# A change to a kernel

A Trainium2 kernel in Tile for eight cores. Each change is traced through the code before it is run; then its result is given, and at the end why.

## The inputs

From the reference program:

~~~python
D_MODEL = 1024
BATCH = 1
SEQ = 512
DEPTH = 2
DEC_BATCH = 1
DEC_SEQ = 512
PAST_LEN = 128
N_MIXERS = 2
D_INNER = D_MODEL
HEAD_DIM = 64
N_HEADS = D_INNER // HEAD_DIM
DECAY_LORA = max(32, int(round(1.8 * D_MODEL ** 0.5 / 32)) * 32)
ICLR_LORA = max(32, int(round(1.8 * D_MODEL ** 0.5 / 32)) * 32)
N_SHIFT_MIX = 7
LNX_EPS = 64e-5
RMS_EPS = 1e-6
GRID_W = 64
WIN_ROWS = 8
WIN_COLS = 16
Q_COL_BLOCK = 16
KEY_COL_SPAN = Q_COL_BLOCK + WIN_COLS
NEG_INF = -1e30
kernel_name = 'hybrid_rwkv7_natten2d_gated_encoder'
_drawn_inputs = setup_float32
def setup_float32(seed: int = 0) -> dict:
    key = jax.random.key(0)
    ks = jax.random.split(key, 32)
    f32 = jnp.float32
    nrm = lambda kk, shape, scale: jax.random.normal(kk, shape, f32) * scale
    na = (DEPTH + 1) // 2
    nb = DEPTH // 2
    E, D = D_INNER, D_MODEL
    return {
        'x_prompt': nrm(ks[0], (BATCH, SEQ, D), 1.0),
        'x_sample': nrm(ks[1], (DEC_BATCH, DEC_SEQ, D), 1.0),
        'pre_norm_g': 1.0 + nrm(ks[2], (DEPTH, D), 0.05),
        'post_norm_g': 1.0 + nrm(ks[3], (DEPTH, D), 0.05),
        'rk_mu': jax.random.uniform(ks[4], (na, N_SHIFT_MIX, D), f32),
        'rk_w_r': nrm(ks[5], (na, D, E), D ** -0.5),
        'rk_w_k': nrm(ks[6], (na, D, E), D ** -0.5),
        'rk_w_v': nrm(ks[7], (na, D, E), D ** -0.5),
        'rk_w_z': nrm(ks[8], (na, D, E), D ** -0.5),
        'rk_w0': jax.random.uniform(ks[9], (na, 2, E), f32, minval=-6.5, maxval=-1.5),
        'rk_w1': nrm(ks[10], (na, 2, D, DECAY_LORA), D ** -0.5),
        'rk_w2': nrm(ks[11], (na, 2, DECAY_LORA, E), 0.1 * DECAY_LORA ** -0.5),
        'rk_a0': nrm(ks[12], (na, 2, E), 0.1),
        'rk_a1': nrm(ks[13], (na, 2, D, ICLR_LORA), D ** -0.5),
        'rk_a2': nrm(ks[14], (na, 2, ICLR_LORA, E), 0.1 * ICLR_LORA ** -0.5),
        'rk_k_k': 0.85 + nrm(ks[15], (na, E), 0.05),
        'rk_k_a': 1.0 + nrm(ks[16], (na, E), 0.05),
        'rk_r_k': nrm(ks[17], (na, N_HEADS, HEAD_DIM), 0.1),
        'rk_lnx_w': 1.0 + nrm(ks[18], (na, E), 0.05),
        'rk_lnx_b': nrm(ks[19], (na, E), 0.02),
        'rk_w_o': nrm(ks[20], (na, E, D), E ** -0.5),
        'na_w_in': nrm(ks[21], (nb, D, 4 * E), D ** -0.5),
        'na_b_in': nrm(ks[22], (nb, 4 * E), 0.02),
        'na_rpb': nrm(ks[23], (nb, N_HEADS, 2 * WIN_ROWS - 1, 2 * WIN_COLS - 1), 0.1),
        'na_w_o': nrm(ks[24], (nb, E, D), E ** -0.5),
        'na_b_o': nrm(ks[25], (nb, D), 0.02),
    }
def setup_float32(seed=0):
    import zlib
    import numpy as np
    out = dict(_drawn_inputs(seed))
    spreads = {}
    factors = {'rk_w1': 8.0, 'rk_w2': 8.0}
    for name, (base, spread) in spreads.items():
        noise = np.random.default_rng([zlib.crc32(name.encode()), seed]).standard_normal(out[name].shape)
        drawn = base * np.exp(spread * noise) if base else spread * noise
        out[name] = __import__('jax').numpy.asarray(drawn.astype(out[name].dtype))
    for name, factor in factors.items():
        out[name] = (out[name] * factor).astype(out[name].dtype)
    return out
def setup_inputs():
    return {k: jnp.asarray(v).astype(jnp.bfloat16) for k, v in setup_float32(0).items()}
~~~

## The kernel

This version passes the check below. Parts that the changes do not touch are left out, as marked.

~~~python
import numpy as np
import ml_dtypes
from concourse import mybir
import concourse.bass as bass
from concourse.libnrt import PhysicalAddress, get_dma_mask_from_physical, logical_to_physical_core_id
from concourse.kernels.custom_comms.operand import DstId, remote_transfer
AF = mybir.ActivationFunctionType
OP = mybir.AluOpType
AX = mybir.AxisListType
bf = mybir.dt.bfloat16
f32 = mybir.dt.float32
RG = [list(range(8))]
KAP = float(np.exp(-0.5))
ALL = ("core_a", "core_b", "hbm")
def input_shard_spec():
    return {
        "rk_w0": (None, None, ALL),
        "rk_w2": (None, None, None, ALL),
        "rk_a0": (None, None, ALL),
        "rk_a2": (None, None, None, ALL),
        "rk_k_k": (None, ALL),
        "rk_k_a": (None, ALL),
# ... lines 23 to 27 left out
def _consts():
# ... lines 29 to 45 left out
    cols = [ident, i2, up_s, up_i, lo_s, lo_i, lo_s, up_s, oneb, flip, cen, blk, shift, hal]
    c = np.concatenate(cols, axis=1)
    reset = np.tile((np.arange(1024) % 64 != 0).astype(np.float64)[None, :], (128, 1))
    neg = np.zeros((128, 4, 8, 32))
    for slot, n in enumerate((3, 2, 1, 0)):
# ... lines 51 to 55 left out
        neg[:, slot] = np.tile(m[::-1], (8, 1))[:, None, :]
# ... lines 57 to 66 left out
def kernel(tc, ins, outs):
    nc = tc.nc
    PE, POOL = nc.tensor, nc.gpsimd
    cnt = [0.0, 0.0]
    def fsz(ap):
        n = 1
        for v in ap.shape[1:]:
            n *= v
        return n
    class Counted:
        def __init__(self, eng, idx, fix, rate):
            self.e, self.i, self.f, self.r = eng, idx, fix, rate
        def __getattr__(self, nm):
            fn = getattr(self.e, nm)
            def call(*a, **k):
                o = a[1] if nm == "tensor_reduce" else a[0]
                n = fsz(o)
                r = self.r
                if nm in ("tensor_scalar",):
                    r = r / 3
                if nm == "tensor_tensor_scan":
                    r = r * 2
                cnt[self.i] += self.f + n * r
                return fn(*a, **k)
            return call
    ACT = Counted(nc.scalar, 0, 60, 1 / 1.2)
    DVE = Counted(nc.vector, 1, 66, 1 / 0.96)
# ... lines 94 to 98 left out
    pad_d = nc.dram_tensor("rpb_pad", [2, 15, 64], bf)
    def evac(out, in_, n=None):
        n = fsz(in_)
        ca, cd = 60 + n / 1.2, 70 + n / 0.96
        if cnt[0] + ca <= cnt[1] + cd:
            return ACT.copy(out, in_)
        return DVE.tensor_copy(out, in_)
    def evac16(out, in_):
        n = fsz(in_)
        ca, cd = 60 + n / 1.2, 66 + n / 1.92
        if cnt[0] + ca <= cnt[1] + cd:
            return ACT.copy(out, in_)
        cnt[1] -= n / 1.92
        return DVE.tensor_copy(out, in_)
    def rebalance():
        cnt[0] = cnt[1] = 0.0
    from contextlib import ExitStack
    es = ExitStack()
    with es:
        wp = es.enter_context(tc.tile_pool(name="wp", bufs=1))
        pp = es.enter_context(tc.tile_pool(name="pp", bufs=1))
        ps = es.enter_context(tc.tile_pool(name="ps", bufs=8, space=bass.MemoryType.PSUM))
        def bank():
            return ps.tile([128, 512], f32, name="bank", tag="bank")
        def bank16():
            return ps.tile([128, 1024], bf, name="bank16", tag="bank")
        KEEP = ("x", "XT", "V", "CC")
        def T(shape, dt_, name):
            nb = int(np.prod(shape[1:])) * (4 if dt_ == f32 else 2)
            if nb == 2048 and name not in KEEP:
                return pp.tile(shape, dt_, name=name, tag="K2", bufs=26)
            if nb == 1024 and name != "RST" and dt_ == bf:
                return pp.tile(shape, dt_, name=name, tag="K1", bufs=8)
            if nb == 4096:
                return pp.tile(shape, dt_, name=name, tag="K4", bufs=16)
            return pp.tile(shape, dt_, name=name)
# ... lines 135 to 140 left out
        CC = T([128, c_np.shape[1]], bf, "CC")
# ... lines 142 to 147 left out
        VEC = T([128, 128], bf, "VEC")
        VEC2 = T([128, 128], bf, "VEC2")
        nc.scalar.dma_start(out=CC[:], in_=c_d[:, :])
        nh = T([128, 16], f32, "nh")
# ... lines 152 to 157 left out
        def after(i, *deps):
            for d_ in deps:
                tc.add_manual_dep(i.ins, d_.ins.name, mybir.DependencyInfo(mybir.DependencyClass.Sync, mybir.DependencyReason.DATA), reason="order")
            return i
        def rsqrt(out, in_, e):
            lg = T([128, out.shape[-1]], f32, "lg")
            ACT.activation(lg[:], in_, AF.Ln, bias=eps[:, e:e + 1])
            ACT.activation(out, lg[:], AF.Exp, scale=-0.5)
        def keep_warm(n, dep):
            b = bank()
            for i in range(n):
                m = PE.matmul(b[:], lhsT=I128, rhs=CC[:, 0:512], start=True, stop=True)
                if i == 0:
                    after(m, dep)
# ... lines 172 to 184 left out
        ):
            n = ap.shape[0]
            if nm == "lnw":
                NV = r0
# ... lines 189 to 199 left out
        def wload(name, ap, after=None, ng=2, cols=False):
            t = wp.tile([128, 8, 1024], bf, name=name, tag="W", bufs=4)
            v = ap.rearrange("(k p) n -> p k n", p=128)
            for g in range(ng):
                n_ = 8 // ng
                if cols:
                    cl = slice(1024 // ng * g, 1024 // ng * (g + 1))
                    i = nc.sync.dma_start(out=t[:, :, cl], in_=v[:, :, cl])
                else:
                    i = nc.sync.dma_start(out=t[:, n_ * g:n_ * g + n_, :], in_=v[:, n_ * g:n_ * g + n_, :])
                if after is not None:
                    tc.add_manual_dep(i.ins, after[g * len(after) // ng].ins.name, mybir.DependencyInfo(mybir.DependencyClass.Sync, mybir.DependencyReason.DATA), reason="pace the loads")
            return t
# ... lines 213 to 215 left out
        RST = T([128, 512], bf, "RST")
        nc.sync.dma_start(out=RST[:], in_=reset_d[:, 0:512])
        Wk = wload("Wk", ins["rk_w_k"][0], cols=True)
        I128 = CC[:, 0:128]
        I2 = CC[:, 128:192]
        mask_xm = [CC[:, 192:320], CC[:, 320:448]]
        mask_l = [CC[:, 448:512], CC[:, 512:576]]
        ONEB = CC[:, 576:578]
        FLIP = CC[:, 578:706]
        CEN = CC[:, 706:834]
        BLK = CC[:, 834:962]
        SHIFT = CC[:, 962:1090]
        HAL = CC[0:4, 1090:1218]
        x = T([128, 1024], bf, "x")
        scr = T([128, 1024], bf, "scr")
        def rstd(src, n, nparts, name):
            ss = T([128, 1], f32, name + "_ss")
            rs = T([128, 1], f32, name + "_rs")
            ACT.activation(scr[0:nparts, 0:n], src, AF.Square, accum_out=ss[0:nparts, :])
            DVE.tensor_scalar(ss[0:nparts, :], ss[0:nparts, :], 1.0 / 1024, 1e-6, OP.mult, OP.add)
            POOL.tensor_tensor(rs[0:nparts, :], ss[0:nparts, :], nh[0:nparts, 0:1], OP.pow)
            return rs
# ... lines 238 to 244 left out
        DVE.tensor_scalar(ss0[:], ss0[:], 1.0 / 1024, 1e-6, OP.mult, OP.add)
        POOL.tensor_tensor(rs0[:], ss0[:], nh[:, 0:2], OP.pow)
        DG = T([128, 2, 128], bf, "DG")
        DS = T([128, 2, 128], bf, "DS")
        DH = T([4, 128], bf, "DH")
        for j in range(2):
            DVE.tensor_scalar(DG[:, j, :], I128, rs0[:, j:j + 1], sel[:, j:j + 1], OP.mult, OP.mult)
        for j in range(2):
            DVE.tensor_scalar(DS[:, j, :], SHIFT, rs0[:, j:j + 1], sel[:, j:j + 1], OP.mult, OP.mult)
        DVE.tensor_scalar(ssh[:], ssh[:], 1.0 / 1024, 1e-6, OP.mult, OP.add)
        POOL.tensor_tensor(rsh[:], ssh[:], nh[0:4, 0:1], OP.pow)
        DVE.tensor_scalar(DH[:], HAL, rsh[:], sel[0:4, 2:3], OP.mult, OP.mult)
        wb = bank()
        for i in range(7):
            PE.matmul(wb[:], lhsT=I128, rhs=CC[:, 0:512], start=True, stop=True)
        vps = bank16()
        PE.transpose(vps[:, 0:NV], VEC[0:NV, :], I128[0:NV, 0:NV])
        VT = T([128, 128], f32, "VT")
        DVE.tensor_copy(VT[:, 0:NV], vps[:, 0:NV])
        muT = VT[:, offs["mu"]:offs["mu"] + 56].rearrange("p (j k) -> p j k", k=8)
        hw0 = T([128, 4], f32, "hw0")
        DVE.tensor_scalar(hw0[:], VT[:, offs["w0"]:offs["w0"] + 4], 0.5, None, OP.mult)
        ka2 = T([128, 2], f32, "ka2")
        DVE.tensor_scalar(ka2[:, 0:1], VT[:, offs["ka"]:offs["ka"] + 1], 0.5, None, OP.mult)
        DVE.tensor_scalar(ka2[:, 1:2], VT[:, offs["ka"]:offs["ka"] + 1], -0.5, 1.0, OP.mult, OP.add)
        W1M = T([128, 8, 4, 64], bf, "W1M")
        for j in (0, 2, 1, 3):
            POOL.tensor_tensor(W1M[:, :, j, :], W1S[:, :, j, :], muT[:, 3 + j, :].unsqueeze(2).to_broadcast([128, 8, 64]), OP.mult)
        XT = T([128, 8, 128], bf, "XT")
        XX = T([128, 8, 128], bf, "XX")
# ... lines 275 to 287 left out
        for t_, b_ in ((XT, b1), (XX, bx)):
# ... lines 289 to 291 left out
        def coll(out, in_, **kw):
            with tc.collective(replica_groups=RG, shared_outs=[out], sems=1) as cc:
                inc = cc.remote_dma_broadcast_einops(out, in_, remote_sem=cc.sems[0], **kw)
                cc.wait_inc(cc.sems[0], inc, acquire=[out])
        def a2a(out, in_):
            coll(out[:], in_[:], rearrange="R p S f -> S p R f")
        vps2 = bank16()
        PE.transpose(vps2[:, 0:NV2], VEC2[0:NV2, :], I128[0:NV2, 0:NV2])
        DVE.tensor_copy(VT[:, NV:NV + NV2], vps2[:, 0:NV2])
        HB = T([128, 256], bf, "HB")
        HID = T([128, 8, 256], bf, "HID")
# ... lines 303 to 309 left out
        he = ACT.copy(HB[:, 128:256], hb[:, 128:256])
        coll(HID[:], HB[:], repeat="R p f -> S p R f")
        def lerp(j, na):
            t = T([128, 8, 128], bf, f"xl{j}")
            for k in range(na):
                ACT.activation(t[:, k, :], XX[:, k, :], AF.Copy, scale=muT[:, j, k:k + 1])
            if na < 8:
                DVE.tensor_tensor(t[:, na:], XX[:, na:], muT[:, j, na:].unsqueeze(2).to_broadcast([128, 8 - na, 128]), OP.mult)
            for k in (slice(0, 4), slice(4, 8)):
                DVE.tensor_tensor(t[:, k], t[:, k], XT[:, k], OP.add)
            return t
        def proj_fm(src, W, col0, out, post=None, mid=None, dep=None):
            for g in range(2):
                b = bank()
                for c in range(4):
                    cc_ = g * 4 + c
                    for k in range(8):
                        m_ = PE.matmul(b[:, c * 128:(c + 1) * 128], lhsT=W[:, k, col0 + cc_ * 128:col0 + (cc_ + 1) * 128], rhs=src[:, k, :], start=(k == 0), stop=(k == 7))
                        if dep is not None and g == 0 and c == 0 and k == 0:
                            after(m_, dep)
                o = out[:, g * 4:(g + 1) * 4, :]
                bi = b[:].rearrange("p (c t) -> p c t", c=4)
                if post is None:
                    last = evac(o, bi, 512)
                else:
                    last = post(g, o, bi)
                if mid is not None and g == 0:
                    mid()
            return last
        kS = T([128, 8, 128], bf, "kS")
        rS = T([128, 8, 128], bf, "rS")
        vS = T([128, 8, 128], bf, "vS")
        KT = T([128, 8, 128], bf, "KT")
        RT = T([128, 8, 128], bf, "RT")
        V = T([128, 8, 128], bf, "V")
        xk = lerp(1, 4)
        def proj_r(dep):
            def mid():
                kkn2(0)
                kkn2(1)
            def post(g, o, bi):
                return ACT.copy(o, bi)
            proj_fm(xr, Wr, 0, rS, post=post, mid=mid, dep=dep)
            a2a(RT, rS)
        def proj_v():
            for g in range(2):
                b = bank()
                for k in range(8):
                    PE.matmul(b[:], lhsT=xv[:, k, :], rhs=Wv[:, k, g * 512:(g + 1) * 512], start=(k == 0), stop=(k == 7))
                evac(vS[:, g * 4:(g + 1) * 4, :], b[:].rearrange("p (c t) -> p c t", c=4), 512)
            a2a(V, vS)
        zlast = [None]
        def silu_fm(src, W, col0, out, bias=None):
            def post(g, o, bi):
                zc = T([128, 4, 128], bf, f"zc{g}")
                th = T([128, 4, 128], bf, f"zth{g}")
                if bias is None:
                    ACT.activation(th[:], bi, AF.Tanh, scale=0.5)
                    ACT.copy(zc[:], bi)
                else:
                    DVE.tensor_tensor(zc[:], bi, bias[:, g * 4:(g + 1) * 4].unsqueeze(2).to_broadcast([128, 4, 128]), OP.add)
                    ACT.activation(th[:], zc[:], AF.Tanh, scale=0.5)
                DVE.tensor_scalar(th[:], th[:], 0.5, 0.5, OP.mult, OP.add)
                zlast[0] = DVE.tensor_tensor(o, th[:], zc[:], OP.mult)
            proj_fm(src, W, col0, out, post)
        KTf = KT[:].rearrange("p r t -> p (r t)")
        RTf = RT[:].rearrange("p r t -> p (r t)")
        v8 = lambda t: t.rearrange("p (c t) -> p c t", t=128)
        v3 = lambda t: t.rearrange("p (c t) -> p c t", t=64)
        AR = [T([128, 8, 2, 128], bf, f"AR{d}") for d in range(2)]
        BF_ = [T([128, 1024], bf, f"BF{d}") for d in range(2)]
        KF = [T([128, 1024], bf, f"KF{d}") for d in range(2)]
        PC = [T([128, 16], f32, f"PC{d}") for d in range(2)]
        KD = [T([128, 1024], bf, f"KD{d}") for d in range(2)]
        Er = [T([128, 1024], bf, f"Er{d}") for d in range(2)]
        Ea = [T([128, 1024], bf, f"Ea{d}") for d in range(2)]
        Eb = [T([128, 1024], bf, f"Eb{d}") for d in range(2)]
        ah = [T([128, 1024], bf, f"ah{d}") for d in range(2)]
        half = [slice(0, 512), slice(512, 1024)]
# ... lines 389 to 394 left out
        POOL.memset(zt[:], 0.0)
        XI, BM, LM, Z, KTk, GT, HS, FT, WA = ([None, None] for _ in range(9))
        for d in range(2):
            XI[d] = T([128, 2, 8, 2, 64], bf, f"XI{d}")
            BM[d] = T([128, 2, 8, 2, 64], bf, f"BM{d}")
            for h in range(2):
                POOL.tensor_copy(XI[d][:, h, :, 1, :], I2.unsqueeze(1).to_broadcast([128, 8, 64]))
        sg, sc = {}, {}
        lexp = [None]
        def dec_tanh(d, g):
            b = bank()
            PE.matmul(b[:], lhsT=W2S[64 * d:64 * d + 64, 0, :], rhs=HID[64 * d:64 * d + 64, g * 4:(g + 1) * 4, 0:128], start=True, stop=True)
            sg[d, g] = T([128, 512], f32, f"sg{d}{g}")
            ACT.activation(sg[d, g][:], b[:], AF.Tanh, bias=hw0[:, d:d + 1], scale=0.5)
        def dec_ah(d, g):
            b = bank()
            PE.matmul(b[:], lhsT=W2S[64 * d:64 * d + 64, 1, :], rhs=HID[64 * d:64 * d + 64, g * 4:(g + 1) * 4, 128:256], start=True, stop=True)
            ACT.activation(ah[d][:, half[g]], b[:], AF.Tanh, bias=hw0[:, 2 + d:3 + d], scale=0.5)
        def dec_scan(d, g):
            s_ = sg[d, g]
            DVE.tensor_scalar(s_[:], s_[:], 0.5, 0.5, OP.mult, OP.add)
            c_ = sc[d, g] = T([128, 512], f32, f"sc{d}{g}")
            if d == 0:
                DVE.tensor_tensor_scan(c_[:, ::-1], RST[:, 0:512], s_[:, ::-1], 0.0, OP.mult, OP.add)
            else:
                DVE.tensor_tensor_scan(c_[:], RST[:, 0:512], s_[:], 0.0, OP.mult, OP.add)
        def dec_exp(d, g):
            c_ = v3(sc[d, g][:])
            src = c_[:, :, 1:64] if d == 0 else c_[:, :, 0:63]
            o = slice(0, 63) if d == 0 else slice(1, 64)
            cs = slice(g * 8, (g + 1) * 8)
            ACT.activation(v3(Eb[d][:])[:, cs, o], src, AF.Exp, scale=-KAP)
            lexp[0] = ACT.activation(v3(Ea[d][:])[:, cs, :], c_, AF.Exp, scale=KAP)
        def dec_exp2(d, g):
            c_ = v3(sc[d, g][:])
            src = c_[:, :, 1:64] if d == 0 else c_[:, :, 0:63]
            o = slice(0, 63) if d == 0 else slice(1, 64)
            cs = slice(g * 8, (g + 1) * 8)
            ACT.activation(v3(Er[d][:])[:, cs, o], src, AF.Exp, scale=KAP)
            ACT.activation(PC[d][:, cs], c_[:, :, 0 if d == 0 else 63], AF.Exp, scale=-KAP)
        KKN = T([128, 1024], bf, "KKN")
        k2 = T([128, 1024], bf, "k2")
        kkv = T([128, 1024], bf, "kkv")
        ssn = T([128, 16], f32, "ssn")
        rnf = T([128, 16], f32, "rnf")
        def kkn(g):
            hf_ = half[g]
            kv = DVE.tensor_scalar(kkv[:, hf_], KTf[:, hf_], VT[:, offs["kk"]:offs["kk"] + 1], -1.0, OP.mult, OP.mult)
            DVE.tensor_tensor(k2[:, hf_], kkv[:, hf_], kkv[:, hf_], OP.mult)
            ssb = bank()
            for r in range(4):
                sm = PE.matmul(ssb[:, r * 2:r * 2 + 2], lhsT=k2[:, g * 512 + r * 128:g * 512 + (r + 1) * 128], rhs=ONEB, start=True, stop=True)
            g8 = slice(g * 8, (g + 1) * 8)
            DVE.tensor_scalar(ssn[:, g8], ssb[:, 0:8], 1e-24, None, OP.max)
            POOL.tensor_tensor(rnf[:, g8], ssn[:, g8], nh[:, 0:8], OP.pow)
            return kv, sm
        def kkn2(g):
            hf_ = half[g]
            g8 = slice(g * 8, (g + 1) * 8)
            rb = T([128, 8, 64], bf, f"rb{g}")
            DVE.tensor_copy(rb[:], rnf[:, g8].unsqueeze(2).to_broadcast([128, 8, 64]))
            b = bank()
            for r4 in range(4):
                PE.matmul(b[:, r4 * 128:(r4 + 1) * 128], lhsT=rb[:, r4 * 2:r4 * 2 + 2, :].rearrange("p h k -> p (h k)"), rhs=I128, start=True, stop=True)
            DVE.tensor_tensor(KKN[:, hf_], kkv[:, hf_], b[:], OP.mult)
        def dec_ab(d, g):
            hf_ = half[g]
            cs = slice(g * 8, (g + 1) * 8)
            DVE.tensor_tensor(AR[d][:, 4 * g:4 * g + 4, 0, :], v8(KKN[:, hf_]), v8(Ea[d][:, hf_]), OP.mult)
            kt = T([128, 512], bf, f"kt{d}")
            POOL.tensor_scalar(kt[:], ah[d][:, hf_], ka2[:, 0:1], ka2[:, 1:2], OP.mult, OP.add)
            at = T([128, 512], bf, f"at{d}")
            DVE.tensor_scalar(at[:], ah[d][:, hf_], -0.5, -0.5, OP.mult, OP.add)
            DVE.tensor_tensor(at[:], at[:], KKN[:, hf_], OP.mult)
            DVE.tensor_tensor(BF_[d][:, hf_], at[:], Eb[d][:, hf_], OP.mult)
            POOL.tensor_tensor(KD[d][:, hf_], KTf[:, hf_], kt[:], OP.mult)
            POOL.tensor_tensor(KF[d][:, hf_], KD[d][:, hf_], Eb[d][:, hf_], OP.mult)
        dg = [(d, g) for g in range(2) for d in range(2)]
        def dec_mid():
            for d, g in dg:
                dec_tanh(d, g)
        ke = proj_fm(xk, Wk, 0, kS, mid=dec_mid)
        a2a(KT, kS)
        xr = lerp(0, 0)
        xv = lerp(2, 0)
        for d, g in dg:
            dec_ah(d, g)
        for d, g in dg[:2]:
            dec_scan(d, g)
            dec_exp(d, g)
        kv0 = kkn(0)
        kv1 = kkn(1)
        Wr = wload("Wr", ins["rk_w_r"][0], after=[he, kv0[0]], ng=2, cols=True)
        for d, g in dg[2:]:
            dec_scan(d, g)
            dec_exp(d, g)
        Wv = wload("Wv", ins["rk_w_v"][0], after=[kv1[0], lexp[0]], ng=4)
        proj_r(kv1[1])
        for g in range(2):
            for d in range(2):
                dec_ab(d, g)
        proj_v()
        for d, g in dg:
            dec_exp2(d, g)
            DVE.tensor_tensor(AR[d][:, 4 * g:4 * g + 4, 1, :], v8(RTf[:, half[g]]), v8(Er[d][:, half[g]]), OP.mult)
        L0 = [None, None]
        rebalance()
        def feat1(d):
            L0[d] = T([128, 2, 8, 64], bf, f"L0{d}")
            bs = [bank(), bank()]
            for c in range(16):
                for h in range(2):
                    hp_ = slice(64 * h, 64 * h + 64)
                    r, b_ = c // 2, c % 2
                    PE.matmul(bs[h][64 * b_:64 * b_ + 64, r * 64:(r + 1) * 64], lhsT=AR[d][hp_, r, 0, 64 * b_:64 * b_ + 64], rhs=BF_[d][hp_, c * 64:(c + 1) * 64], start=True, stop=True)
            for h in range(2):
                DVE.tensor_tensor(L0[d][:, h, :, :], bs[h][:].rearrange("p (r x) -> p r x", r=8), mask_l[d].unsqueeze(1).to_broadcast([128, 8, 64]), OP.mult)
        def feat2(d, lh, post):
            for g in range(2):
                bs = [bank(), bank()]
                for c8 in range(8):
                    c = g * 8 + c8
                    r4, b_ = c8 // 2, c8 % 2
                    for h in range(2):
                        hp_ = slice(64 * h, 64 * h + 64)
                        PE.matmul(bs[h][64 * b_:64 * b_ + 64, r4 * 128:(r4 + 1) * 128], lhsT=lh[hp_, c * 64:(c + 1) * 64], rhs=ARc(d, c // 2, b_, hp_), start=True, stop=True)
                for h in range(2):
                    post(d, g, h, bs[h][:].rearrange("p (r x t) -> p r x t", r=4, x=2))
        def post_xm(d, g, h, b4):
            r_ = slice(4 * g, 4 * g + 4)
            bc = lambda m: m.unsqueeze(1).to_broadcast([128, 4, 64])
            DVE.tensor_tensor(XI[d][:, h, r_, 0, :], b4[:, :, 0, :], bc(mask_xm[d][:, 0:64]), OP.mult)
            ACT.copy(BM[d][:, h, r_, 1, :], b4[:, :, 1, :])
            POOL.tensor_tensor(BM[d][:, h, r_, 1, :], BM[d][:, h, r_, 1, :], bc(mask_xm[d][:, 64:128]), OP.mult)
        def post_lm(d, g, h, b4):
            r_ = slice(4 * g, 4 * g + 4)
            o = LM[d][:, h, r_, :, :]
            evac(o, b4)
            of = o.rearrange("p r x t -> p r (x t)")
            POOL.tensor_tensor(of, of, mask_xm[d].unsqueeze(1).to_broadcast([128, 4, 128]), OP.mult)
        def fill_tok(d):
            Z[d] = T([128, 2, 8, 2, 64], bf, f"Z{d}")
            KTk[d] = T([128, 8, 128], bf, f"KTk{d}")
            for src, dst in ((lambda r: AR[d][:, r, 0, :], Z[d][:, :, :, 0, :].rearrange("p h r k -> p r h k")),
                             (lambda r: BF_[d][:, r * 128:(r + 1) * 128], BM[d][:, :, :, 0, :].rearrange("p h r k -> p r h k")),
                             (lambda r: KF[d][:, r * 128:(r + 1) * 128], KTk[d][:].rearrange("p r (h k) -> p r h k", h=2))):
                t_ = bank16()
                for r in range(8):
                    PE.transpose(t_[:, r * 128:(r + 1) * 128], src(r), I128)
                evac(dst, t_[:].rearrange("p (r h k) -> p r h k", r=8, h=2))
        def fill_lm(d):
            LM[d] = T([128, 2, 8, 2, 64], bf, f"LM{d}")
            feat2(d, KF[d], post_lm)
        VF = T([128, 8, 128], bf, "VF")
        VC = T([128, 8, 128], bf, "VC")
        def fill_v():
            t_ = bank16()
            for r in range(8):
                PE.transpose(t_[:, r * 128:(r + 1) * 128], V[:, r, :], I128)
            for g in range(2):
                evac(VF[:, 4 * g:4 * g + 4, :], t_[:, g * 512:(g + 1) * 512].rearrange("p (r t) -> p r t", r=4))
            for g in range(2):
                b = bank()
                for r4 in range(4):
                    PE.matmul(b[:, r4 * 128:(r4 + 1) * 128], lhsT=VF[:, 4 * g + r4, :], rhs=CEN, start=True, stop=True)
                evac(VC[:, 4 * g:4 * g + 4, :], b[:].rearrange("p (r t) -> p r t", r=4))
        def fill_lv(d):
            for g in range(2):
                bs = [bank(), bank()]
                for h in range(2):
                    for r4 in range(4):
                        r = g * 4 + r4
                        for q in range(2):
                            qs = slice(64 * q, 64 * q + 64)
                            PE.matmul(bs[q][qs, (h * 4 + r4) * 64:(h * 4 + r4 + 1) * 64], lhsT=LM[d][qs, h, r, 0, :], rhs=VC[qs, r, h * 64:(h + 1) * 64], start=True, stop=True)
                for q in range(2):
                    qs = slice(64 * q, 64 * q + 64)
                    evac(Z[d][qs, :, g * 4:(g + 1) * 4, 1, :], bs[q][qs, :].rearrange("p (h r v) -> p h r v", h=2, r=4))
        ZG = T([128, 8, 128], bf, "ZG")
        for d in range(2):
            feat1(d)
            feat2(d, BF_[d], post_xm)
        XQ = [XI[0], XI[1]]
        lve = [None]
        L = [L0[0], L0[1]]
        qss = [slice(0, 64), slice(64, 128)]
        def level(d, lvl):
            XQd, Ld = XQ[d], L[d]
            XQn = T([128, 2, 8, 2, 64], bf, f"XQ{d}_{lvl % 2}")
            Ln = T([128, 2, 8, 64], bf, f"L{d}_{lvl % 2}") if lvl < 5 else None
            full = lvl < 4
            if lvl < 5:
                bs = [bank(), bank()]
                for r in range(8):
                    for s in range(2):
                        for q in range(2):
                            PE.matmul(bs[q][64 * s:64 * s + 64, r * 64:(r + 1) * 64], lhsT=XQd[qss[q], s, r, 0, :], rhs=Ld[qss[q], s, r, :], start=True, stop=True)
                for q in range(2):
                    lve[0] = evac(Ln[:, q, :, :], bs[q][:].rearrange("p (r t) -> p r t", r=8))
            if full:
                for g in range(2):
                    bs = [bank(), bank()]
                    r_ = slice(4 * g, 4 * g + 4)
                    for s in range(2):
                        os_ = qss[s]
                        for q in range(2):
                            PE.matmul(bs[q][os_, :].rearrange("p (r x t) -> p r x t", r=4, x=2)[:, :, 0, :], lhsT=zt[qss[q], 0:64], rhs=XQd[qss[q], s, r_, 0, :], start=True, stop=False)
                        for q in range(2):
                            PE.matmul(bs[q][os_, :].rearrange("p (r x t) -> p r x t", r=4, x=2)[:, :, 1, :], lhsT=I2[qss[q], :], rhs=XQd[qss[q], s, r_, 1, :], start=False, stop=False)
                    for r4 in range(4):
                        for s in range(2):
                            for q in range(2):
                                PE.matmul(bs[q][qss[s], r4 * 128:(r4 + 1) * 128], lhsT=Ld[qss[q], s, g * 4 + r4, :], rhs=XQd[qss[q], s, g * 4 + r4, :, :], start=False, stop=(r4 == 3))
                    for q in range(2):
                        evac(XQn[:, q, r_, :, :], bs[q][:].rearrange("p (r x t) -> p r x t", r=4, x=2))
# ... lines 610 to 623 left out
        def load_bias():
            BIAS = T([128, 2, 4, 256], bf, "BIAS")
            NEG = T([128, 4, 256], bf, "NEG")
            nc.sync.dma_start(out=NEG[:], in_=neg_d[:, :].rearrange("p (n k) -> p n k", n=4))
            RP = T([30, 64], bf, "RP")
# ... lines 629 to 631 left out
            B1 = [pp.tile([16, 4, 15, 32], bf, name=f"B1_{h}", tag="K4", bufs=16) for h in range(2)]
# ... lines 633 to 639 left out
        def bonus():
# ... lines 641 to 645 left out
            for g in range(2):
                bb = bank()
                PE.matmul(bb[:], lhsT=BLK, rhs=rk1[:, g * 512:(g + 1) * 512], start=True, stop=True)
                g4 = slice(4 * g, 4 * g + 4)
                DVE.tensor_tensor(bVT[:, g4, :], bb[:].rearrange("p (r t) -> p r t", r=4), VF[:, g4, :], OP.mult)
                DVE.tensor_scalar(bVT[:, g4, :], bVT[:, g4, :], VT[:, offs["lnb"]:offs["lnb"] + 1], None, OP.add)
            return bVT
        fills = {0: fill_tok, 1: fill_lm, 3: fill_lv}
        for lvl in range(6):
# ... lines 655 to 658 left out
                if lvl in fills:
                    fills[lvl](d)
            if lvl == 0:
                Wz = wload("Wz", ins["rk_w_z"][0], after=[lve[0]])
            if lvl == 2:
                Wo = wload("Wo", ins["rk_w_o"][0], after=[lve[0]])
                BIAS, NEG = load_bias()
            if lvl == 3:
                for d in range(2):
                    GT[d] = T([128, 2, 8, 128], bf, f"GT{d}")
                    POOL.memset(GT[d][:], 0.0)
                bVT = bonus()
            if lvl == 4:
                silu_fm(XT, Wz, 0, ZG)
                after(nc.scalar.preload_act_table_set("natural_log_exp_and_others"), zlast[0])
        Wq = wload("Wq", ins["na_w_in"][0][:, 0:1024], after=[lve[0]])
        Wk2 = wload("Wk2", ins["na_w_in"][0][:, 1024:2048])
        Wv2 = wload("Wv2", ins["na_w_in"][0][:, 2048:3072])
        gpB = T([128, 2, 1024], bf, "gpB")
        boB = T([128, 1024], bf, "boB")
        nc.sync.dma_start(out=gpB[:], in_=ins["post_norm_g"][:, :].partition_broadcast(128))
        nc.sync.dma_start(out=boB[:], in_=ins["na_b_o"][0].partition_broadcast(128))
        for d in range(2):
            WA[d] = T([128, 2, 8, 2, 64], bf, f"WA{d}")
            for h in range(2):
                for g in range(2):
                    bs = [bank(), bank()]
                    for r4 in range(4):
                        r = g * 4 + r4
                        for q in range(2):
                            PE.matmul(bs[q][qss[q], r4 * 128:(r4 + 1) * 128], lhsT=XQ[d][qss[q], h, r, 1, :], rhs=Z[d][qss[q], h, r, :, :], start=True, stop=True)
                    for q in range(2):
                        evac(WA[d][qss[q], h, g * 4:(g + 1) * 4, :, :], bs[q][qss[q], :].rearrange("p (r x t) -> p r x t", r=4, x=2))
        for d in range(2):
            HS[d] = T([128, 2, 8, 64], bf, f"HS{d}")
            FT[d] = T([128, 2, 8, 64], bf, f"FT{d}")
            for g in range(2):
                r_ = slice(4 * g, 4 * g + 4)
                bs = [bank(), bank()]
                for h in range(2):
                    for q in range(2):
                        PE.matmul(bs[q][qss[h], :].rearrange("p (r x t) -> p r x t", r=4, x=2)[:, :, 1, :], lhsT=zt[qss[q], 0:64], rhs=I2[qss[q], :].unsqueeze(1).to_broadcast([64, 4, 64]), start=True, stop=False)
                    for q in range(2):
                        PE.matmul(bs[q][qss[h], :].rearrange("p (r x t) -> p r x t", r=4, x=2)[:, :, 0, :], lhsT=I2[qss[q], :], rhs=I2[qss[q], :].unsqueeze(1).to_broadcast([64, 4, 64]), start=False, stop=False)
                for r4 in range(4):
                    r = 4 * g + r4
# ... lines 705 to 723 left out
        for t_, src, j in ((xt_, xp, 0), (x, xs, 1)):
# ... lines 725 to 728 left out
        yb = [[ps.tile([128, 256], f32, name=f"yb{i}{h}", tag="bank") for h in range(2)] for i in range(2)]
# ... lines 730 to 746 left out
        SS = [[None] * 8, [None] * 8]
        def ch(c, s):
            return s * 4 + c // 2, c % 2
        def y1(c):
            for s in range(2):
                r, b_ = ch(c, s)
                for h in range(2):
                    hs_ = slice(64 * h, 64 * h + 64)
                    yi, yj = rpos[r]
                    o = yb[yi][h][64 * b_:64 * b_ + 64, yj * 64:(yj + 1) * 64]
                    ds_ = [d for d in range(2) if (c if d == 0 else 7 - c) > 0]
                    for i, d in enumerate(ds_):
                        st = c if d == 0 else 7 - c
                        PE.matmul(o, lhsT=FT[d][hs_, b_, r, :], rhs=SS[d][st][hs_, s, :], start=False, stop=(c in (0, 2, 5, 7) and s == 1 and i == len(ds_) - 1))
        OS = T([128, 8, 128], bf, "OS")
        OR = T([128, 8, 128], bf, "OR")
        def gnorm(i):
            y2s = T([128, 2, 4, 64], f32, f"y2s{i}")
            sq = T([128, 8], f32, f"sq{i}")
            rsd = T([128, 8], f32, f"rsd{i}")
            for h in range(2):
                sqi = ACT.activation(y2s[:, h], yb[i][h][:].rearrange("p (r v) -> p r v", v=64), AF.Square, scale=0.125)
            DVE.tensor_reduce(sq[:], y2s[:].rearrange("p h r v -> p (h r) v"), AX.X, OP.add)
            rsqrt(rsd[:], sq[:], 1)
            return (rsd,)
        def gn_scale(i, rsd):
            Yn = T([128, 4, 2, 64], bf, f"Yn{i}")
            for h in range(2):
                yi = DVE.tensor_tensor(Yn[:, :, h, :], yb[i][h][:].rearrange("p (r v) -> p r v", v=64), rsd[:, 4 * h:4 * h + 4].unsqueeze(2).to_broadcast([128, 4, 64]), OP.mult)
            return Yn, yi
        def gn_turn(Yn):
            tb = ps.tile([128, 512], bf, name="gtb", tag="bank")
            for j in range(4):
                ti = PE.transpose(tb[:, j * 128:(j + 1) * 128], Yn[:, j].rearrange("p h v -> p (h v)"), I128)
            return tb, ti
        def gn_out(i, s, tb):
            rs_ = slice(4 * s + 1, 4 * s + 3) if i == 0 else slice(4 * s, 4 * s + 4, 3)
            return DVE.scalar_tensor_tensor(OS[:, rs_, :], tb[:, s * 256:(s + 1) * 256].rearrange("p (r t) -> p r t", r=2), VT[:, offs["lnw"]:offs["lnw"] + 1], bVT[:, rs_, :], OP.mult, OP.add)
# ... lines 785 to 823 left out
        def inv_rms(ss, name):
            lg = T([128, 1], f32, name + "_lg")
            be = T([128, 1], f32, name + "_be")
            rs = T([128, 1], f32, name + "_rs")
            def first():
                DVE.tensor_scalar(be[:], ss[:, 0:1], 1e-6, None, OP.add)
            def second():
                ACT.activation(lg[:], ss[:, 1:2], AF.Ln, bias=be[:])
                ACT.activation(rs[:], lg[:], AF.Exp, scale=-0.5)
                return rs
            return first, second
        def outproj(src, W, layer, xin, xout, bias=None, nwarm=0):
            bs = [bank(), bank()]
            if bias is not None:
# ... lines 838 to 882 left out
        vlast = [None]
        def addb(i, scale=None):
            def post(g, o, bi):
                bb = binT[:, i * 8 + g * 4:i * 8 + (g + 1) * 4].unsqueeze(2).to_broadcast([128, 4, 128])
                vlast[0] = DVE.tensor_tensor(o, bi, bb, OP.add)
            return post
        QR, KR, VR = (T([128, 8, 128], bf, n) for n in ("QR", "KR", "VR"))
        after(nc.scalar.preload_act_table_set("exp_and_others"), xte1)
        QP = T([128, 2, 4, 128], bf, "QP")
# ... lines 892 to 899 left out
        FO = wp.tile([128, 8, 1024], bf, name="FO", tag="W", bufs=4)
# ... lines 901 to 905 left out
        VP = [T([128, 4, 8, 32], bf, f"VP{s}") for s in range(2)]
# ... lines 907 to 911 left out
        P = [T([128, 4, 256], bf, f"P{u}") for u in range(4)]
        PT = [T([128, 4, 2, 128], bf, f"PT{u}") for u in range(4)]
        VB = [T([128, 4, 2, 128], bf, f"VB{s}") for s in range(2)]
# ... lines 915 to 933 left out
        def exps(u):
            for sl in range(4):
                ACT.activation(P[u][:, sl, :], sb[u][sl // 2][:, (sl % 2) * 256:(sl % 2) * 256 + 256], AF.Exp, bias=mx[u][:, sl:sl + 1], accum_out=sme[u][:, sl:sl + 1])
        def cp(e, out, in_):
            return DVE.tensor_copy(out, in_) if e == "D" else ACT.copy(out, in_)
        def probs(u, eng):
            pb = bank16()
            for sl in range(4):
                if sl % 2 == 0:
                    DVE.reciprocal(rc[u][:, sl:sl + 2], sme[u][:, sl:sl + 2])
                (POOL if sl == 3 and u < 2 else DVE).tensor_scalar(P[u][:, sl, :], P[u][:, sl, :], rc[u][:, sl:sl + 1], None, OP.mult)
                for j in range(2):
                    smm = PE.transpose(pb[:, (sl * 2 + j) * 128:(sl * 2 + j + 1) * 128], P[u][:, sl, j * 128:(j + 1) * 128], I128)
            for g in range(2):
                cp(eng[g], PT[u][:, 2 * g:2 * g + 2], pb[:, 512 * g:512 * g + 512].rearrange("p (n j v) -> p n j v", n=2, j=2))
            return smm
        def values(s, eng):
            vb = bank16()
            for n in range(4):
                for j in range(2):
                    PE.transpose(vb[:, (n * 2 + j) * 128:(n * 2 + j + 1) * 128], VP[s][:, n, 4 * j:4 * j + 4, :].rearrange("p a b -> p (a b)"), I128)
            for g in range(2):
                cp(eng[g], VB[s][:, 2 * g:2 * g + 2], vb[:, 512 * g:512 * g + 512].rearrange("p (n j v) -> p n j v", n=2, j=2))
        OT = T([128, 8, 2, 64], bf, "OT")
        O4 = OT[:].rearrange("p r a (n c) -> p n (r a) c", n=4)
        def mix(s):
            ob = bank()
            for n in range(4):
                for h in range(2):
                    hs_ = slice(64 * h, 64 * h + 64)
                    for j in range(2):
                        om = PE.matmul(ob[hs_, n * 128:(n + 1) * 128], lhsT=VB[s][:, n, j, hs_], rhs=PT[2 * s + h][:, 3 - n, j, :], start=(j == 0), stop=(j == 1))
            ov = ob[:].rearrange("p (n r c) -> p n r c", n=4, r=8)
            DVE.tensor_copy(O4[:, :, 8 * s:8 * s + 4, :], ov[:, :, 0:4])
            oe = ACT.copy(O4[:, :, 8 * s + 4:8 * s + 8, :], ov[:, :, 4:8])
            return om, oe
# ... lines 970 to 972 left out
        def zproj(g, dep):
            b = bank()
            for c in range(4):
                for k in range(8):
                    zm = PE.matmul(b[:, c * 128:(c + 1) * 128], lhsT=Wz2[:, k, (g * 4 + c) * 128:(g * 4 + c + 1) * 128], rhs=XT1[:, k, :], start=(k == 0), stop=(k == 7))
                    if c == 0 and k == 0:
                        after(zm, dep)
            DVE.tensor_tensor(zc[g][:], b[:].rearrange("p (c t) -> p c t", c=4), binT[:, 24 + g * 4:28 + g * 4].unsqueeze(2).to_broadcast([128, 4, 128]), OP.add)
        def zgate(g, eng):
            eng.tensor_scalar(th[g][:], th[g][:], 0.5, 0.5, OP.mult, OP.add)
            eng.tensor_tensor(ZG2[:, 4 * g:4 * g + 4, :], th[g][:], zc[g][:], OP.mult)
# ... lines 984 to 1033 left out
~~~

## The check

Each version is built for the chip and then run in the instruction-level simulator with its race detector on. The run must end, and the outputs must be finite and agree with the reference within bounds. A version can fail by a data race, a semaphore race, a deadlock, NaN or inf, wrong values, a read of memory that it has not written, or a refusal by the build. The simulator fills memory that was never written with NaN and refuses most reads of bytes that still belong to an earlier tile. Tile gives a tile its slot at its first write; tiles of one tag take their slots in the order in which the code first writes them, while other ready work may be reordered; a deadlock over slots is found when the kernel is built.

## Change 1, to the kernel above

~~~diff
--- before.py
+++ after.py
@@ -120,6 +120,8 @@
         ps = es.enter_context(tc.tile_pool(name="ps", bufs=8, space=bass.MemoryType.PSUM))
         def bank():
             return ps.tile([128, 512], f32, name="bank", tag="bank")
+        def bankh():
+            return ps.tile([128, 512], bf, name="bankh", tag="bank")
         def bank16():
             return ps.tile([128, 1024], bf, name="bank16", tag="bank")
         KEEP = ("x", "XT", "V", "CC")
@@ -259,6 +261,8 @@
             PE.matmul(wb[:], lhsT=I128, rhs=CC[:, 0:512], start=True, stop=True)
         vps = bank16()
         PE.transpose(vps[:, 0:NV], VEC[0:NV, :], I128[0:NV, 0:NV])
+        for i in range(4):
+            PE.matmul(wb[:], lhsT=I128, rhs=CC[:, 0:512], start=True, stop=True)
         VT = T([128, 128], f32, "VT")
         DVE.tensor_copy(VT[:, 0:NV], vps[:, 0:NV])
         muT = VT[:, offs["mu"]:offs["mu"] + 56].rearrange("p (j k) -> p j k", k=8)
@@ -409,7 +413,7 @@
         def dec_ah(d, g):
             b = bank()
             PE.matmul(b[:], lhsT=W2S[64 * d:64 * d + 64, 1, :], rhs=HID[64 * d:64 * d + 64, g * 4:(g + 1) * 4, 128:256], start=True, stop=True)
-            ACT.activation(ah[d][:, half[g]], b[:], AF.Tanh, bias=hw0[:, 2 + d:3 + d], scale=0.5)
+            lexp[0] = ACT.activation(ah[d][:, half[g]], b[:], AF.Tanh, bias=hw0[:, 2 + d:3 + d], scale=0.5)
         def dec_scan(d, g):
             s_ = sg[d, g]
             DVE.tensor_scalar(s_[:], s_[:], 0.5, 0.5, OP.mult, OP.add)
@@ -446,7 +450,8 @@
                 sm = PE.matmul(ssb[:, r * 2:r * 2 + 2], lhsT=k2[:, g * 512 + r * 128:g * 512 + (r + 1) * 128], rhs=ONEB, start=True, stop=True)
             g8 = slice(g * 8, (g + 1) * 8)
             DVE.tensor_scalar(ssn[:, g8], ssb[:, 0:8], 1e-24, None, OP.max)
-            POOL.tensor_tensor(rnf[:, g8], ssn[:, g8], nh[:, 0:8], OP.pow)
+            ACT.activation(rnf[:, g8], ssn[:, g8], AF.Ln)
+            ACT.activation(rnf[:, g8], rnf[:, g8], AF.Exp, scale=-0.5)
             return kv, sm
         def kkn2(g):
             hf_ = half[g]
@@ -473,35 +478,37 @@
         def dec_mid():
             for d, g in dg:
                 dec_tanh(d, g)
-        ke = proj_fm(xk, Wk, 0, kS, mid=dec_mid)
-        a2a(KT, kS)
         xr = lerp(0, 0)
         xv = lerp(2, 0)
+        def kpost(g, o, bi):
+            return ACT.copy(o, bi)
+        ke = proj_fm(xk, Wk, 0, kS, post=kpost, mid=dec_mid)
+        a2a(KT, kS)
         for d, g in dg:
             dec_ah(d, g)
+        after(nc.scalar.preload_act_table_set("natural_log_exp_and_others"), lexp[0])
         for d, g in dg[:2]:
             dec_scan(d, g)
             dec_exp(d, g)
         kv0 = kkn(0)
         kv1 = kkn(1)
-        Wr = wload("Wr", ins["rk_w_r"][0], after=[he, kv0[0]], ng=2, cols=True)
+        Wr = wload("Wr", ins["rk_w_r"][0], after=[he, he, he, kv0[0]], ng=4, cols=True)
         for d, g in dg[2:]:
             dec_scan(d, g)
             dec_exp(d, g)
-        Wv = wload("Wv", ins["rk_w_v"][0], after=[kv1[0], lexp[0]], ng=4)
         proj_r(kv1[1])
         for g in range(2):
             for d in range(2):
                 dec_ab(d, g)
-        proj_v()
         for d, g in dg:
             dec_exp2(d, g)
-            DVE.tensor_tensor(AR[d][:, 4 * g:4 * g + 4, 1, :], v8(RTf[:, half[g]]), v8(Er[d][:, half[g]]), OP.mult)
+            arx = DVE.tensor_tensor(AR[d][:, 4 * g:4 * g + 4, 1, :], v8(RTf[:, half[g]]), v8(Er[d][:, half[g]]), OP.mult)
+        Wv = wload("Wv", ins["rk_w_v"][0], after=[arx], ng=4)
         L0 = [None, None]
         rebalance()
         def feat1(d):
             L0[d] = T([128, 2, 8, 64], bf, f"L0{d}")
-            bs = [bank(), bank()]
+            bs = [bankh(), bankh()]
             for c in range(16):
                 for h in range(2):
                     hp_ = slice(64 * h, 64 * h + 64)
@@ -511,7 +518,7 @@
                 DVE.tensor_tensor(L0[d][:, h, :, :], bs[h][:].rearrange("p (r x) -> p r x", r=8), mask_l[d].unsqueeze(1).to_broadcast([128, 8, 64]), OP.mult)
         def feat2(d, lh, post):
             for g in range(2):
-                bs = [bank(), bank()]
+                bs = [bankh(), bankh()]
                 for c8 in range(8):
                     c = g * 8 + c8
                     r4, b_ = c8 // 2, c8 % 2
@@ -524,14 +531,11 @@
             r_ = slice(4 * g, 4 * g + 4)
             bc = lambda m: m.unsqueeze(1).to_broadcast([128, 4, 64])
             DVE.tensor_tensor(XI[d][:, h, r_, 0, :], b4[:, :, 0, :], bc(mask_xm[d][:, 0:64]), OP.mult)
-            ACT.copy(BM[d][:, h, r_, 1, :], b4[:, :, 1, :])
-            POOL.tensor_tensor(BM[d][:, h, r_, 1, :], BM[d][:, h, r_, 1, :], bc(mask_xm[d][:, 64:128]), OP.mult)
+            DVE.tensor_tensor(BM[d][:, h, r_, 1, :], b4[:, :, 1, :], bc(mask_xm[d][:, 64:128]), OP.mult)
         def post_lm(d, g, h, b4):
             r_ = slice(4 * g, 4 * g + 4)
             o = LM[d][:, h, r_, :, :]
-            evac(o, b4)
-            of = o.rearrange("p r x t -> p r (x t)")
-            POOL.tensor_tensor(of, of, mask_xm[d].unsqueeze(1).to_broadcast([128, 4, 128]), OP.mult)
+            DVE.tensor_tensor(o.rearrange("p r x t -> p r (x t)"), b4.rearrange("p r x t -> p r (x t)"), mask_xm[d].unsqueeze(1).to_broadcast([128, 4, 128]), OP.mult)
         def fill_tok(d):
             Z[d] = T([128, 2, 8, 2, 64], bf, f"Z{d}")
             KTk[d] = T([128, 8, 128], bf, f"KTk{d}")
@@ -541,7 +545,7 @@
                 t_ = bank16()
                 for r in range(8):
                     PE.transpose(t_[:, r * 128:(r + 1) * 128], src(r), I128)
-                evac(dst, t_[:].rearrange("p (r h k) -> p r h k", r=8, h=2))
+                evac16(dst, t_[:].rearrange("p (r h k) -> p r h k", r=8, h=2))
         def fill_lm(d):
             LM[d] = T([128, 2, 8, 2, 64], bf, f"LM{d}")
             feat2(d, KF[d], post_lm)
@@ -552,15 +556,15 @@
             for r in range(8):
                 PE.transpose(t_[:, r * 128:(r + 1) * 128], V[:, r, :], I128)
             for g in range(2):
-                evac(VF[:, 4 * g:4 * g + 4, :], t_[:, g * 512:(g + 1) * 512].rearrange("p (r t) -> p r t", r=4))
-            for g in range(2):
-                b = bank()
+                evac16(VF[:, 4 * g:4 * g + 4, :], t_[:, g * 512:(g + 1) * 512].rearrange("p (r t) -> p r t", r=4))
+            for g in range(2):
+                b = bankh()
                 for r4 in range(4):
                     PE.matmul(b[:, r4 * 128:(r4 + 1) * 128], lhsT=VF[:, 4 * g + r4, :], rhs=CEN, start=True, stop=True)
-                evac(VC[:, 4 * g:4 * g + 4, :], b[:].rearrange("p (r t) -> p r t", r=4))
+                evac16(VC[:, 4 * g:4 * g + 4, :], b[:].rearrange("p (r t) -> p r t", r=4))
         def fill_lv(d):
             for g in range(2):
-                bs = [bank(), bank()]
+                bs = [bankh(), bankh()]
                 for h in range(2):
                     for r4 in range(4):
                         r = g * 4 + r4
@@ -569,7 +573,7 @@
                             PE.matmul(bs[q][qs, (h * 4 + r4) * 64:(h * 4 + r4 + 1) * 64], lhsT=LM[d][qs, h, r, 0, :], rhs=VC[qs, r, h * 64:(h + 1) * 64], start=True, stop=True)
                 for q in range(2):
                     qs = slice(64 * q, 64 * q + 64)
-                    evac(Z[d][qs, :, g * 4:(g + 1) * 4, 1, :], bs[q][qs, :].rearrange("p (h r v) -> p h r v", h=2, r=4))
+                    evac16(Z[d][qs, :, g * 4:(g + 1) * 4, 1, :], bs[q][qs, :].rearrange("p (h r v) -> p h r v", h=2, r=4))
         ZG = T([128, 8, 128], bf, "ZG")
         for d in range(2):
             feat1(d)
@@ -584,13 +588,13 @@
             Ln = T([128, 2, 8, 64], bf, f"L{d}_{lvl % 2}") if lvl < 5 else None
             full = lvl < 4
             if lvl < 5:
-                bs = [bank(), bank()]
+                bs = [bankh(), bankh()]
                 for r in range(8):
                     for s in range(2):
                         for q in range(2):
                             PE.matmul(bs[q][64 * s:64 * s + 64, r * 64:(r + 1) * 64], lhsT=XQd[qss[q], s, r, 0, :], rhs=Ld[qss[q], s, r, :], start=True, stop=True)
                 for q in range(2):
-                    lve[0] = evac(Ln[:, q, :, :], bs[q][:].rearrange("p (r t) -> p r t", r=8))
+                    lve[0] = evac16(Ln[:, q, :, :], bs[q][:].rearrange("p (r t) -> p r t", r=8))
             if full:
                 for g in range(2):
                     bs = [bank(), bank()]
@@ -659,6 +663,7 @@
                 if lvl in fills:
                     fills[lvl](d)
             if lvl == 0:
+                proj_v()
                 Wz = wload("Wz", ins["rk_w_z"][0], after=[lve[0]])
             if lvl == 2:
                 Wo = wload("Wo", ins["rk_w_o"][0], after=[lve[0]])
@@ -682,13 +687,13 @@
             WA[d] = T([128, 2, 8, 2, 64], bf, f"WA{d}")
             for h in range(2):
                 for g in range(2):
-                    bs = [bank(), bank()]
+                    bs = [bankh(), bankh()]
                     for r4 in range(4):
                         r = g * 4 + r4
                         for q in range(2):
                             PE.matmul(bs[q][qss[q], r4 * 128:(r4 + 1) * 128], lhsT=XQ[d][qss[q], h, r, 1, :], rhs=Z[d][qss[q], h, r, :, :], start=True, stop=True)
                     for q in range(2):
-                        evac(WA[d][qss[q], h, g * 4:(g + 1) * 4, :, :], bs[q][qss[q], :].rearrange("p (r x t) -> p r x t", r=4, x=2))
+                        evac16(WA[d][qss[q], h, g * 4:(g + 1) * 4, :, :], bs[q][qss[q], :].rearrange("p (r x t) -> p r x t", r=4, x=2))
         for d in range(2):
             HS[d] = T([128, 2, 8, 64], bf, f"HS{d}")
             FT[d] = T([128, 2, 8, 64], bf, f"FT{d}")
~~~

### Trace

1. Hunks in order.
- `bankh()` is added: [128, 512] bf16, PSUM tag "bank", 1 KiB in a 2 KiB bank.
- Four more warm-up matmuls into `wb` after the first transpose.
- `dec_ah` stores its activation in `lexp[0]`.
- `kkn` computes `rnf` by Ln and Exp on ACT instead of POOL pow.
- The `xr`, `xv` lerps move ahead of the k projection, which gets `kpost`; an activation-table preload follows `dec_ah`.
- `Wr` is loaded in four column chunks; the `Wv` load moves behind `arx`; `proj_v()` moves to the end of level 0.
- `feat1`, `feat2`, the VC product, `fill_lv`, the L update and WA use `bankh`. Masks in `post_xm` and `post_lm` are applied by DVE straight from PSUM, and several `evac` become `evac16`.

2. Warm-up. Does a second set of writes to `wb` disturb `vps`? `wb` is a different tile, and two live PSUM tiles never share a bank. All eleven matmuls have `start=True, stop=True` and the same operands. No printed line reads `wb`. Its slot is held slightly longer, with seven others remaining. This closes.

3. `rnf`. Could Ln meet zero? `DVE.tensor_scalar(ssn[:, g8], ssb[:, 0:8], 1e-24, None, OP.max)` gives at least 1e-24, so Ln is at least about -55.3. Exp of +27.6 is about 1e12, finite in f32. For typical sums of squares the result is the inverse square root; the shipped exp error of some hundred ULP is far below bf16 rounding. The second activation reads and writes `rnf` in place on ACT; the dependency is tracked. ACT may read and write SBUF f32. `kkn2` reads it after both.

4. Tables. Can a Tanh run with the wrong table set? The preload depends on `lexp[0]`, which at that point is the `dec_ah` for (1,1), the last of `dg`. ACT is in-order, but an earlier `dec_ah` might be scheduled later. The Trainium skill says a missing function writes wrong data silently, yet also that a load is put before every activation that needs one. A misplaced preload therefore costs time only. Later, `silu_fm` at level 4 uses Tanh, followed by its own preload.

5. The k projection. `kpost` returns an instruction, so `last = post(g, o, bi)` is defined. `mid` still runs after g = 0. The lerps read `XX`, `XT` and `muT`, written earlier. With `na` = 0, no ACT part runs and `t[:, 0:]` covers all eight k before the add reads it.

6. `Wr` pacing. With `ng=4` and a list of four, `g * 4 // 4` gives 0, 1, 2, 3: `he, he, he, kv0[0]`. Column slices are 256 wide: 0:256, 256:512, 512:768, 768:1024. All are written. `proj_r` reads c = 0..7 at 128 columns each, so every column is covered.

7. `Wv` and deadlock. Could `arx` need `Wv`? It reads `RTf`, filled by `a2a(RT, rS)` from `proj_r`, plus `Er` from `dec_exp2`. None uses `Wv`. The index `g * 1 // 4` is 0 for every g, so the one-entry list suffices. `Wz` waits for `lve[0]`, a level 0 evacuation, which needs `XI` and `L0` but not V. W slots in code order are Wk, Wr, Wv, Wz, then Wo; four buffers hold the first four, and Wo takes a freed one. No cycle appears.

8. Moved V. Who reads `V` before `proj_v`? The only printed reader is `fill_v`, whose call is not printed (lines 655 to 658 are left out). `VC` is first needed in `fill_lv` at level 3. `fill_tok` at level 0 and `fill_lm` at level 1 read no V. `bonus` at level 3 reads `VF`. The position is unseen, so nothing is charged against it.

9. Tag K2, 26 slots of 2048 bytes. `xv` now lives until after level 0. Around the last `dec_ab` the live tiles include: scr, Er two, Eb two, xv, KT, ah two, sc four, Ea two, KKN, RT, BF two, KD two, KF two, which is 23. Before the change `xv` was also live there, because `proj_v` followed `dec_ab`. Afterwards the sc, E and ah tiles and KKN are released, leaving room for L0, L, KTk and `vS`. At the earlier lerps the live tiles include scr, XX, Er, Eb, xk, xr, xv and four sg, and the count is smaller. No blockage follows from the printed allocations.

10. bf16 matmul outputs. Is any accumulation carried in `bankh`? In `feat1` each (c, h) writes one region once with `start=True, stop=True`: c = 0 to partitions 0:64, columns 0:64; c = 1 to 64:128, columns 0:64; c = 15 to 64:128, columns 448:512. `feat2` writes c8 = 0..7 in 128-column pieces ending at 512. VC, `fill_lv`, L and WA are also single matmuls. The accumulating group in `level`, with `start=False`, keeps `bs = [bank(), bank()]` in f32. Low-precision accumulation thus has no place.

11. Is the bf16 output itself allowed? The Trainium skill's PSUM page gives TensorE output on trn2 as fp32 except transposes. That is a real objection: six sites break that statement as written. Whether this builder refuses a single-shot bf16 output is not shown by any printed line; the skill describes no check of that kind. If accepted, each result rounds to bf16 once, the same rounding `evac` made into bf16 SBUF. This stays open as the principal risk.

12. Row tiles. `feat1` and `feat2` put h, the row half, in `bs[h]`; L, `fill_lv` and WA put q in `bs[q]`. Each bank receives writes from one row tile only, so no collision between row tiles arises. Halving the width does not change the bank assignment.

13. New DVE operands. `post_xm` and `post_lm` each read one PSUM tensor and one SBUF mask, within the one-PSUM-input limit. `b4` after merging is [128, 4, 128], matching the mask broadcast and the LM slice. `BM` part 1 is written by DVE and part 0 by `fill_tok`, disjoint. Removing the POOL operations removes only in-place passes; the product is the same. `fill_lv` and WA evacuate only the written partitions `qs`, and all 512 columns were written, so no NaN is picked up.

14. Weighing. Slots, waits, indices and read-before-write places close on printed lines, apart from the unprinted `fill_v` call. The riskiest new access is the bf16 matmul output; its numbers are safe because every such matmul has `start=True, stop=True` with f32 kept for the accumulating groups. A refusal by the build is the foremost alternative, and it would come before everything else. The forecast is a pass, with that reservation.

Verdict before the run: it passes the check (chance of passing: 62 in 100).

### Result

The version was refused by the build.

~~~text
AssertionError: matmul output must be fp32 out.dtype=bfloat16
~~~

## Trying a fix

Step 11 already found this fault: `out.dtype=bfloat16` is the dtype of the `bankh` tiles, which `feat1`, `feat2` and four other sites give to `PE.matmul`. One definition serves every site, so its dtype is the line to mend; the transposes that use `bank16` keep it.

~~~diff
--- before.py
+++ after.py
@@ -122,5 +122,5 @@
             return ps.tile([128, 512], f32, name="bank", tag="bank")
         def bankh():
-            return ps.tile([128, 512], bf, name="bankh", tag="bank")
+            return ps.tile([128, 512], f32, name="bankh", tag="bank")
         def bank16():
             return ps.tile([128, 1024], bf, name="bank16", tag="bank")
~~~

Every `bankh` tile becomes fp32 and fills one 2 KiB bank, the size its tag already has, so the matmul assertion closes and no slot count changes. The direct DVE masks and `evac16` read fp32 and write bf16 to SBUF as before; `evac16` now merely underestimates a DVE copy. The remaining risk lies in what the refusal hid: the moved `proj_v` against the unseen `fill_v` call, and the tag K2 order. Both look sound, so a pass is likely. Chance of passing: 86 in 100.

The patched version passed the check.

The pass confirms that `bankh` was the only fault that the check finds, and that the moved `proj_v`, a risk the forecast tied to the unseen `fill_v` call, is accepted too. The patch cures the fault for the check; it was not run on a chip. It gives up the bf16 PSUM output at six sites, while the reordering and the direct masks stay. `evac16` could become `evac` where it reads fp32.

## Why change 1 failed

The deciding rule is the fp32 output that a matmul needs. The Trainium skill's PSUM page gives it too: TensorE writes fp32 on trn2, except for transposes, which write the input dtype. Hence `bank16()` stays legal under `PE.transpose`. Before the change, the same matmuls were protected because they wrote `bank()` tiles in f32.

On a chip. The build refuses this version, so no program exists and nothing reaches a chip.

The trace in hindsight. Step 11 reached the cause and then let it go. It said that "six sites break that statement as written", a correct count, and then that a refusal "is not shown by any printed line". It left open that the builder might accept what the PSUM page's access table excludes for a matmul that is not a transpose. Its remark that "the skill describes no check of that kind" is false: below that table the same page reports a verifier check on the dtypes of PSUM writers. The `bf` in `bankh` and the `PE.matmul` calls on it were enough to decide.

Step 10 asked only whether a bf16 bank accumulates. That question does not matter here, since the dtype alone is refused. Its check of `start=True, stop=True` then reappears in step 14 as the ground for calling the numbers of the bf16 output safe.

Step 14 named the refusal as the main alternative and said it would come first, yet forecast a pass. The sums in steps 2 and 6 (eleven matmuls, 256-column chunks) recount correctly. No step named a second fault, and the pass of the patched version shows none.

To carry over. When a change narrows the dtype of a PSUM tile, list each TensorE instruction that writes it: on trn2 a transpose may write bf16, while a matmul must write fp32 even as a single `start=True, stop=True` product.
